# Engine rebalancing at both ends of the layer: parameter loads, square-root table warm-up, and the final gain multiply

A Trainium2 kernel in raw Bass, reviewed for correctness before it was run.

## The reference

~~~python
import math
import jax, jax.numpy as jnp
from jax import lax
import numpy as np
D_MODEL = 2048
BATCH = 1
SEQ = 256
DEPTH = 1
D_MIX = D_MODEL
D_CONV = D_MIX // 2
CONV_GROUPS = 16
CONV_WIDTH = 3
D_MLSTM = D_MIX - D_CONV
MLSTM_HEADS = 4
MLSTM_HEAD_DIM = D_MLSTM // MLSTM_HEADS
MLSTM_CHUNK = 64
N_KEYS = 128
N_EXPERTS = N_KEYS * N_KEYS
PEER_HEADS = 8
PEER_TOPK = 16
D_KEY = 256
PEER_BLOCK = 128
EPS = 1e-6
D_IN_PROJ = 3 * D_CONV + 4 * D_MLSTM + 2 * MLSTM_HEADS
kernel_name = "hymba_conv_mlstm_peer_layer"
def rmsnorm(x, g):
    xf = x.astype(jnp.float32)
    y = xf * lax.rsqrt(jnp.mean(xf * xf, axis=-1, keepdims=True) + EPS)
    return (y * g.astype(jnp.float32)).astype(x.dtype)
def short_conv_mixer(xin, gate_b, gate_c, conv_w):
    u = gate_c * xin
    seq = u.shape[1]
    up = jnp.pad(u, ((0, 0), (CONV_WIDTH - 1, 0), (0, 0)))
    y = conv_w[0] * up[:, 0:seq]
    for j in range(1, CONV_WIDTH):
        y = y + conv_w[j] * up[:, j:j + seq]
    return gate_b * y
def mlstm_chunkwise(q, k, v, i_pre, log_f):
    bsz, seq, nh, dh = q.shape
    nc = seq // MLSTM_CHUNK
    L = MLSTM_CHUNK
    def to_chunks(t):
        return t.reshape(bsz, nc, L, nh, dh).transpose(1, 0, 3, 2, 4)
    def gate_chunks(t):
        return t.reshape(bsz, nc, L, nh).transpose(1, 0, 3, 2)
    causal = jnp.tril(jnp.ones((L, L), dtype=bool))
    def step(carry, inp):
        C, n, m = carry
        qc, kc, vc, ic, fc = inp
        b = jnp.cumsum(fc, axis=-1)
        dmat = b[..., :, None] - b[..., None, :] + ic[..., None, :]
        dmat = jnp.where(causal, dmat, -jnp.inf)
        inter = b + m[..., None]
        m_loc = jnp.maximum(inter, jnp.max(dmat, axis=-1))
        sw = jnp.einsum('bhjd,bhld->bhjl', qc, kc) * jnp.exp(dmat - m_loc[..., None])
        ei = jnp.exp(inter - m_loc)
        num = ei[..., None] * jnp.einsum('bhvd,bhjd->bhjv', C, qc) + jnp.einsum('bhjl,bhlv->bhjv', sw, vc)
        nq = ei * jnp.einsum('bhd,bhjd->bhj', n, qc) + jnp.sum(sw, axis=-1)
        h = num / jnp.maximum(jnp.abs(nq), jnp.exp(-m_loc))[..., None]
        b_last = b[..., -1]
        g = b_last[..., None] - b + ic
        m_new = jnp.maximum(b_last + m, jnp.max(g, axis=-1))
        decay = jnp.exp(b_last + m - m_new)
        w = jnp.exp(g - m_new[..., None])
        C_new = decay[..., None, None] * C + jnp.einsum('bhl,bhlv,bhld->bhvd', w, vc, kc)
        n_new = decay[..., None] * n + jnp.einsum('bhl,bhld->bhd', w, kc)
        return (C_new, n_new, m_new), h
    init = (jnp.zeros((bsz, nh, dh, dh), jnp.float32),
            jnp.zeros((bsz, nh, dh), jnp.float32),
            jnp.zeros((bsz, nh), jnp.float32))
    _, h = lax.scan(step, init, (to_chunks(q), to_chunks(k), to_chunks(v),
                                 gate_chunks(i_pre), gate_chunks(log_f)))
    return h.transpose(1, 0, 3, 2, 4).reshape(bsz, seq, nh, dh)
def peer_ffn(xn, w_query, sub_keys_1, sub_keys_2, expert_u, expert_v):
    bsz, seq, d = xn.shape
    t = bsz * seq
    xf = xn.reshape(t, d)
    q = (xf @ w_query).reshape(t, PEER_HEADS, D_KEY)
    q1, q2 = q[..., :D_KEY // 2], q[..., D_KEY // 2:]
    s1 = jnp.einsum('thd,nd->thn', q1, sub_keys_1)
    s2 = jnp.einsum('thd,nd->thn', q2, sub_keys_2)
    v1, i1 = lax.top_k(s1, PEER_TOPK)
    v2, i2 = lax.top_k(s2, PEER_TOPK)
    cand = (v1[..., :, None] + v2[..., None, :]).reshape(t, PEER_HEADS, PEER_TOPK * PEER_TOPK)
    sc, ci = lax.top_k(cand, PEER_TOPK)
    a = ci // PEER_TOPK
    bsel = ci % PEER_TOPK
    idx = jnp.take_along_axis(i1, a, axis=-1) * N_KEYS + jnp.take_along_axis(i2, bsel, axis=-1)
    gate = jax.nn.softmax(sc.astype(jnp.float32), axis=-1).astype(xn.dtype)
    nb = t // PEER_BLOCK
    def block(args):
        xb, ib, gb = args
        u = jnp.take(expert_u, ib, axis=0)
        act = jax.nn.gelu(jnp.einsum('td,thkd->thk', xb, u), approximate=False)
        vv = jnp.take(expert_v, ib, axis=0)
        return jnp.einsum('thk,thkd->td', gb * act, vv)
    y = lax.map(block, (xf.reshape(nb, PEER_BLOCK, d),
                        idx.reshape(nb, PEER_BLOCK, PEER_HEADS, PEER_TOPK),
                        gate.reshape(nb, PEER_BLOCK, PEER_HEADS, PEER_TOPK)))
    return y.reshape(bsz, seq, d)
def setup_inputs(seed: int = 0) -> dict:
    key = jax.random.key(seed)
    ks = jax.random.split(key, 16)
    f32 = jnp.float32
    nrm = lambda k, shape, s: jax.random.normal(k, shape, f32) * s
    x = jax.random.normal(ks[0], (BATCH, SEQ, D_MODEL), f32)
    norm_mix_g = 1.0 + nrm(ks[1], (DEPTH, D_MODEL), 0.02)
    w_in = nrm(ks[2], (DEPTH, D_MODEL, D_IN_PROJ), D_MODEL ** -0.5)
    b_igate = nrm(ks[3], (DEPTH, MLSTM_HEADS), 0.1)
    b_fgate = jnp.linspace(3.0, 6.0, MLSTM_HEADS, dtype=f32)[None, :] + nrm(ks[4], (DEPTH, MLSTM_HEADS), 0.1)
    conv_w = nrm(ks[5], (DEPTH, CONV_WIDTH, D_CONV), CONV_WIDTH ** -0.5)
    mlstm_norm_g = 1.0 + nrm(ks[6], (DEPTH, D_MLSTM), 0.02)
    w_out = nrm(ks[7], (DEPTH, D_MIX, D_MODEL), D_MIX ** -0.5)
    norm_ffn_g = 1.0 + nrm(ks[8], (DEPTH, D_MODEL), 0.02)
    w_query = nrm(ks[9], (DEPTH, D_MODEL, PEER_HEADS * D_KEY), D_MODEL ** -0.5)
    sub_keys_1 = nrm(ks[10], (DEPTH, N_KEYS, D_KEY // 2), (D_KEY // 2) ** -0.5)
    sub_keys_2 = nrm(ks[11], (DEPTH, N_KEYS, D_KEY // 2), (D_KEY // 2) ** -0.5)
    expert_u = nrm(ks[12], (DEPTH, N_EXPERTS, D_MODEL), D_MODEL ** -0.5)
    expert_v = nrm(ks[13], (DEPTH, N_EXPERTS, D_MODEL), PEER_HEADS ** -0.5)
    norm_final_g = 1.0 + nrm(ks[14], (D_MODEL,), 0.02)
    return {"x": x, "norm_mix_g": norm_mix_g, "w_in": w_in, "b_igate": b_igate,
            "b_fgate": b_fgate, "conv_w": conv_w, "mlstm_norm_g": mlstm_norm_g,
            "w_out": w_out, "norm_ffn_g": norm_ffn_g, "w_query": w_query,
            "sub_keys_1": sub_keys_1, "sub_keys_2": sub_keys_2, "expert_u": expert_u,
            "expert_v": expert_v, "norm_final_g": norm_final_g}
def reference(x, norm_mix_g, w_in, b_igate, b_fgate, conv_w, mlstm_norm_g, w_out,
              norm_ffn_g, w_query, sub_keys_1, sub_keys_2, expert_u, expert_v, norm_final_g):
    bsz, seq, _ = x.shape
    split_points = [D_CONV, 2 * D_CONV, 3 * D_CONV,
                    3 * D_CONV + D_MLSTM, 3 * D_CONV + 2 * D_MLSTM,
                    3 * D_CONV + 3 * D_MLSTM, 3 * D_CONV + 4 * D_MLSTM,
                    3 * D_CONV + 4 * D_MLSTM + MLSTM_HEADS]
    for layer in range(DEPTH):
        xn = rmsnorm(x, norm_mix_g[layer])
        proj = xn @ w_in[layer]
        cx, cb, cc, q, k, v, o, ig, fg = jnp.split(proj, split_points, axis=-1)
        conv_out = short_conv_mixer(cx, cb, cc, conv_w[layer])
        shp = (bsz, seq, MLSTM_HEADS, MLSTM_HEAD_DIM)
        qf = q.reshape(shp).astype(jnp.float32)
        kf = k.reshape(shp).astype(jnp.float32) * (MLSTM_HEAD_DIM ** -0.5)
        vf = v.reshape(shp).astype(jnp.float32)
        i_pre = (ig + b_igate[layer]).astype(jnp.float32)
        log_f = jax.nn.log_sigmoid((fg + b_fgate[layer]).astype(jnp.float32))
        h = mlstm_chunkwise(qf, kf, vf, i_pre, log_f)
        h = h * lax.rsqrt(jnp.mean(h * h, axis=-1, keepdims=True) + EPS)
        h = h.reshape(bsz, seq, D_MLSTM) * mlstm_norm_g[layer].astype(jnp.float32)
        mlstm_out = (jax.nn.sigmoid(o.astype(jnp.float32)) * h).astype(x.dtype)
        mix = jnp.concatenate([conv_out, mlstm_out], axis=-1) @ w_out[layer]
        x = x + mix
        xn2 = rmsnorm(x, norm_ffn_g[layer])
        x = x + peer_ffn(xn2, w_query[layer], sub_keys_1[layer], sub_keys_2[layer],
                         expert_u[layer], expert_v[layer])
    return rmsnorm(x, norm_final_g)
_drawn_inputs = setup_inputs
def setup_inputs(seed=0):
    import zlib
    import numpy as np
    out = dict(_drawn_inputs(seed))
    spreads = {}
    factors = {'b_igate': 200.0, 'mlstm_norm_g': 11.384, 'norm_final_g': 21.516, 'norm_ffn_g': 11.915}
    for name, (base, spread) in spreads.items():
        noise = np.random.default_rng([zlib.crc32(name.encode()), seed]).standard_normal(out[name].shape)
        drawn = base * np.exp(spread * noise) if base else spread * noise
        out[name] = __import__('jax').numpy.asarray(drawn.astype(out[name].dtype))
    for name, factor in factors.items():
        out[name] = (out[name] * factor).astype(out[name].dtype)
    return out
~~~

## The kernel before

This version passed the check below.

Parts that the change does not touch are left out, as marked.

~~~python
from contextlib import ExitStack
import concourse.bass as bass
from concourse import mybir
ALU = mybir.AluOpType
ACT = mybir.ActivationFunctionType
AX_X = mybir.AxisListType.X
F32 = mybir.dt.float32
F32R = mybir.dt.float32r
BF16 = mybir.dt.bfloat16
U32 = mybir.dt.uint32
P = 128
EPS = 1e-6
LOWEST = -3.4028234663852886e38
def hybrid_layer(nc, x, norm_mix_g, w_in, b_igate, b_fgate, conv_w, mlstm_norm_g, w_out, norm_ffn_g,
                 w_query, sub_keys_1, sub_keys_2, expert_u, expert_v, norm_final_g, out):
    T, D = x.shape[1], x.shape[2]
    TT = T // P
    C = D // P
    NH = b_igate.shape[1]
    DC = conv_w.shape[2]
    DM = mlstm_norm_g.shape[1]
    DH = DM // NH
    NK, DK = sub_keys_1.shape[1], sub_keys_1.shape[2]
    NE = expert_u.shape[1]
    TILES = NE // P
    PH = w_query.shape[2] // (2 * DK)
    TOPK = 16
    PICKS = PH * TOPK
    UW = 1024
    UC = UW // P
    GATES = 2 * NH
    assert (T, D, TILES, PICKS, NK, DK) == (256, 2048, 128, 128, 128, 128) and DC == DM == UW
    RAWS = 4
    GU = 2
    PASSES_IN = ["q", "k", "v", "cx", "cc", "cb", "o"]
    CX, CC, CB, O = range(3, 7)
    MIX = 8
    COLUMN = {"cx": 0, "cb": DC, "cc": 2 * DC, "q": 3 * DC, "k": 3 * DC + DM, "v": 3 * DC + 2 * DM,
              "o": 3 * DC + 3 * DM}
    NIN = len(PASSES_IN)
    PASSES = NIN + 4
    NPU = GU + C * PASSES
    NUU = 2 * TILES
    TB = T // 4
    PICK_TILES, GATE_TILES = 26, TB // 2
    REST0 = PICK_TILES + GATE_TILES
    REST = TILES - REST0
# ... lines 48 to 74 left out
    with ExitStack() as ctx:
        def sb(name, shape, dt=F32):
            return ctx.enter_context(nc.sbuf_tensor(name, shape, dt))
        def sem(name):
            return ctx.enter_context(nc.semaphore(name))
        x_kept = nc.dram_tensor("x_kept", (2, D, T), F32, kind="Internal").ap()
        x1_kept = nc.dram_tensor("x1_kept", (P, TT * D), F32, kind="Internal").ap()
        A = sb("A", [P, TILES * T])
# ... lines 83 to 103 left out
        COLS = 2 * C + UC + 3 * UC
# ... lines 105 to 167 left out
        WORK_END = at
# ... lines 169 to 180 left out
        assert at <= NIN * UC * T and PICK_TILES * T <= 8192
        x1_back = A[:, 0:TT * D].rearrange("p (a d) -> p a d", a=TT)
        g_final = A[:, TT * D:TT * D + D]
        y_out = A[:, TT * D + D:2 * TT * D + D].rearrange("p (a d) -> p a d", a=TT)
        spare = A[:, 2 * TT * D + D:3 * TT * D + D].rearrange("p (a d) -> p a d", a=TT)
        FREED = (2 * TT * D + D) // T + 2
        ps = ctx.enter_context(nc.psum_tensor("ps", [P, 8, 512], F32))
        flat = ps[:, :, :].rearrange("p b n -> p (b n)")
        chunks16 = flat.rearrange("p (c t) -> p c t", t=T)
        natural = flat.rearrange("p (a d) -> p a d", a=TT)
        back = flat[:, 2048:4096].rearrange("p (a d) -> p a d", a=TT)
        raw_landed = [sem(f"raw_landed{i}") for i in range(RAWS)]
        x_landed = [sem(f"x_landed{i}") for i in range(2 * TT)]
        mix_gain_landed, small_landed, keys_landed = (sem("mix_gain_landed"), sem("small_landed"),
                                                      sem("keys_landed"))
        cols_turned, cols_ready = sem("cols_turned"), sem("cols_ready")
        constants, masks = sem("constants"), sem("masks")
        squares_done, mean_done, root_done, rstd_done = (sem("squares_done"), sem("mean_done"),
                                                         sem("root_done"), sem("rstd_done"))
        newton, scaled, scaled_act, inv_ready, turned, hi_taken, lo_taken = (
            sem("newton"), sem("scaled"), sem("scaled_act"), sem("inv_ready"), sem("turned"), sem("hi_taken"),
            sem("lo_taken"))
        warm = sem("warm")
        half_out_act, half_out_dve = sem("half_out_act"), sem("half_out_dve")
        hi_split, lo_split, unit_done, pass_out = (sem("hi_split"), sem("lo_split"), sem("unit_done"),
                                                   sem("pass_out"))
        gates_out, gate_step_pe, gate_step_act, gate_step_dve = (
            sem("gates_out"), sem("gate_step_pe"), sem("gate_step_act"), sem("gate_step_dve"))
        v_turned, v_ready, qk_done, expo_in, expo_out, sw_half, sw_ready, pv_done = (
            sem("v_turned"), sem("v_ready"), sem("qk_done"), sem("expo_in"), sem("expo_out"),
            sem("sw_half"), sem("sw_ready"), sem("pv_done"))
        den_ready, h_scaled, h_squared, h_rstd, h_ready, h_turned = (
            sem("den_ready"), sem("h_scaled"), sem("h_squared"), sem("h_rstd"), sem("h_ready"), sem("h_turned"))
        h_out, conv_step, mix_ready = sem("h_out"), sem("conv_step"), sem("mix_ready")
        mixo_turned, x1_ready, x1_stored = sem("mixo_turned"), sem("x1_ready"), sem("x1_stored")
        keys_turned, keysT_ready, s_done, s_copied = (sem("keys_turned"), sem("keysT_ready"),
                                                      sem("s_done"), sem("s_copied"))
        top_step, soft_in, soft_out, found_ready, found_turned, picks_ready = (
# ... lines 219 to 228 left out
        ah_ready, al_ready, vh_split, vl_split, v_done = (
            sem("ah_ready"), sem("al_ready"), sem("vh_split"), sem("vl_split"), sem("v_done"))
        tail_landed, x2_ready, out_stored = sem("tail_landed"), sem("x2_ready"), sem("out_stored")
        out_ready = [sem(f"out_ready{a}") for a in range(TT)]
        HEADS = range(NH)
        QK_BANK = (6, 7, 4, 5)
        NORM_MIX, NORM_FFN, NORM_FINAL = range(3)
        MS, ROOT, INV, TMP = (stat[:, TT * i:TT * (i + 1)] for i in range(4))
        HN = TT * NH
        NQ, DEN, HSS, HMS, HROOT, HINV, HTMP = (stat[:, 8 + HN * i:8 + HN * (i + 1)] for i in range(7))
        NSQ = (2, 3, 2)
        SQ_PARTS = (((0, UW), (UW, 2 * UW)), ((0, UW), (UW, UW + 512), (UW + 512, 2 * UW)), ((0, UW), (UW, 2 * UW)))
        SQ0 = (0, NSQ[0] * TT, (NSQ[0] + NSQ[1]) * TT)
        sums = lambda r: ssq[:, 0:TT * NSQ[r]].rearrange("p (a n) -> p a n", a=TT)
        with nc.Block() as block:
            @block.sync
            def _(sp):
# ... lines 246 to 282 left out
                for half in range(2):
                    sp.wait_ge(u_done, 2 * REST0 - 1 + half)
                    cs = slice(half * UC, (half + 1) * UC)
                    for n, xx in enumerate((xh3, xl3)):
                        for b in range(B4):
                            sp.dma_start(xx[b * Q32:(b + 1) * Q32, cs, :].bitcast(F32),
                                         x_kept[n].rearrange("(b c q) t -> b q c t", b=B4, q=Q32)[b, :, cs, :])\
                                .then_inc(x_ordered[half], 16)
                with sp.Fori(1, REST // 2) as it:
# ... lines 292 to 298 left out
                for n in range(RAWS):
                    sp.wait_ge(dve_turned, 2 * REST - (2 if n < 2 else 0))
                    sp.dma_start(raw[:, slot_of(NPU + n), :], v_rows[:, n // 2, (n % 2) * UW:(n % 2 + 1) * UW])\
                        .then_inc(raw_landed[slot_of(NPU + n)], 16)
# ... lines 303 to 308 left out
                for h in range(2):
                    for a in range(TT):
                        sp.wait_ge(out_ready[a], h + 1)
                        sp.dma_start(out2[:, a, h * UW:(h + 1) * UW], y_out[:, a, h * UW:(h + 1) * UW])\
                            .then_inc(out_stored, 16)
                sp.wait_ge(out_stored, 16 * TT * 2)
            @block.gpsimd
            def _(pool):
                def first_part(b, tokens, made, free):
                    pool.wait_ge(hot_j_ready, made)
                    if free is not None:
                        pool.wait_ge(gate_block, free)
                    nc.gpsimd.tensor_tensor(hot[:, b, 1, :, :], hot_j[:, :, :],
                                            picks[:, 2, tokens].unsqueeze(2).broadcast_to([P, 4, P]), ALU.mult)                        .then_inc(hot_ready, 1)
                def gelu_to_A(i, b, ready):
                    pool.wait_ge(gelu_done, ready)
                    nc.gpsimd.tensor_tensor(A3[:, i, :], act_out[:, b, :], A3[:, i, :], ALU.mult).then_inc(gated, 1)
                pool.memset(ident[:, :], 0.0).then_inc(constants, 1)
                pool.iota(iota[:, :], [[1, P]], base=0, channel_multiplier=0,
                          allow_small_or_imprecise_dtypes=True).then_inc(constants, 1)
                pool.wait_ge(constants, 2)
                pool.affine_select(out=ident[:, :], in_=ident[:, :], compare_op=ALU.not_equal, fill=1.0,
                                   base=0, pattern=[[-1, P]], channel_multiplier=1).then_inc(constants, 1)
                pool.memset(causal, 1.0).then_inc(masks, 1)
                pool.memset(select, 0.0).then_inc(masks, 1)
                pool.wait_ge(masks, 2)
                for c0 in (0, 2 * P):
                    pool.affine_select(out=causal[:, c0:c0 + P], in_=causal[:, c0:c0 + P], compare_op=ALU.is_ge,
                                       fill=0.0, base=0, pattern=[[1, P]], channel_multiplier=-1)\
                        .then_inc(masks, 1)
                pool.affine_select(out=select, in_=select, compare_op=ALU.not_equal, fill=1.0, base=0,
                                   pattern=[[-1, NH], [0, P]], channel_multiplier=1).then_inc(masks, 1)
                pool.wait_ge(x1_ready, 3 * TT)
                for n in range(4):
                    cs = slice(n * UW, (n + 1) * UW)
                    pool.dma_start(x1_kept[:, cs], x_res.rearrange("p a d -> p (a d)")[:, cs]).then_inc(x1_stored, 16)
                    pool.wait_ge(x1_stored, 16 * (n + 1))
                pool.wait_ge(lo_taken, C + MIX + C)
                for n in range(8):
                    cs = slice(n % 4 * 4, n % 4 * 4 + 4)
                    pool.dma_start(x_kept[n // 4].rearrange("(c p) t -> p c t", p=P)[:, cs, :],
                                   (xh3, xl3)[n // 4][:, cs, :].bitcast(F32)).then_inc(x_kept_sem, 16)
                    pool.wait_ge(x_kept_sem, 16 * (n + 1))
                pool.wait_ge(s_copied, 2 * TT)
# ... lines 353 to 356 left out
                pool.wait_ge(picks_ready, 1)
                first_part(0, slice(0, 4), 1, None)
                for a, b in ((8192, NIN * UC * T), (NIN * UC * T + 2 * TT * D + TT * PH * 256, WORK_END)):
                    pool.memset(A[:, a:b], 1.0).then_inc(ones_set, 1)
                for g in range(1, 4):
                    first_part(g % 2, slice(4 * g, 4 * g + 4), g + 1, g - 1 if g >= 2 else None)
                with pool.Fori(1, TB // 4) as it:
                    for j in range(4):
                        first_part(j % 2, bass.ds(it * 16 + 4 * j, 4), it * 4 + (j + 1), it * 4 + (j - 1))
                pool.wait_ge(gate_applied, TB)
                with pool.Fori(0, REST // 2) as it:
                    gelu_to_A(bass.ds(it * 2 + (REST0 - 1), 1), 1, it * 2 + REST0)
                    gelu_to_A(bass.ds(it * 2 + REST0, 1), 0, it * 2 + (REST0 + 1))
                gelu_to_A(TILES - 1, 1, TILES)
                pool.wait_ge(al_ready, FREED)
                for n in range(4):
                    cs = slice(n * UW, (n + 1) * UW)
                    pool.dma_start(x1_back.rearrange("p a d -> p (a d)")[:, cs], x1_kept[:, cs])\
                        .then_inc(tail_landed, 16)
                    pool.wait_ge(tail_landed, 16 * (n + 1))
                pool.dma_start(g_final, norm_final_g.rearrange("(o d) -> o d", o=1).broadcast_to([P, D]))\
                    .then_inc(tail_landed, 16)
            @block.tensor
            def _(pe):
                def turn_x(round_no):
                    if round_no == NORM_MIX:
                        pe.wait_ge(mix_gain_landed, 16)
                        nc.tensor.transpose(ps[:, 7, 0:C], col_rows[0:C, :], ident[0:C, 0:C]).then_inc(cols_turned, 1)
                    for c in range(C):
                        if c == 0:
                            pe.wait_ge(scaled, 3 * round_no + TT)
                        elif c == UC:
                            pe.wait_ge(scaled, 3 * round_no + TT + 1)
                            pe.wait_ge(scaled_act, round_no + 1)
                        elif c == C - 2 and round_no == NORM_MIX:
                            pe.wait_ge(cols_ready, 1)
                        for a in range(TT):
                            last = nc.tensor.transpose(chunks16[:, c, a * P:(a + 1) * P],
# ... lines 395 to 397 left out
                def project(p, k0=0, k1=C):
                    acc = flat[:, half_of(p) * 2048:(half_of(p) + 1) * 2048]
                    def unit(u_wait, k, j, first):
# ... lines 401 to 407 left out
                        last.then_inc(unit_done, 1)
                    step = 4 if k0 % 4 == 0 and k1 % 4 == 0 and k1 - k0 > 4 else 2
                    if k0 == 0:
                        if 2 <= p < NIN + 2:
# ... lines 412 to 417 left out
                    if k1 - k0 == step:
                        for j in range(step):
                            unit(unit0(p) + k0 + j + 1, k0 + j, j, False)
                    else:
                        with pe.Fori(k0 // step, k1 // step) as it:
                            for j in range(step):
# ... lines 424 to 449 left out
                last.then_inc(gate_step_pe, 1)
                pe.wait_ge(small_landed, 16 * 7)
                nc.tensor.transpose(ps[:, 0, T:T + COLS], col_rows, ident[0:COLS, 0:COLS]).then_inc(cols_turned, 1)
                turn_v(0)
                project(CX, 6, 8)
# ... lines 455 to 568 left out
                def turn_unit(j, landed, free):
# ... lines 570 to 578 left out
                    last.then_inc(u_turned, 1)
                def score_unit(j, ready, free, bank0=4):
                    pe.wait_ge(ul_split, ready)
                    if free is not None:
                        pe.wait_ge(gelu_done, free)
# ... lines 584 to 628 left out
                def gate_body(it, first):
                    for j in range(4):
                        turn_and_score(j, it, 2 * PICK_TILES)
                        if not (first and j == 0):
                            if first and j == 1:
                                pe.wait_ge(picks_ready, 1)
                            gate_tokens((j - 1) % 2, it * 4 + j, None if first and j < 3 else it * 4 + (j - 2))
                gate_body(0, True)
                with pe.Fori(1, TB // 4) as it:
# ... lines 638 to 646 left out
                with pe.Fori(1, REST // 2) as it:
                    for j in range(4):
                        score_unit(j, it * 4 + (2 * REST0 + j + 1),
                                   it * 2 + (REST0 + j // 2 - 1) if j % 2 == 0 else None, 6)
                def sum_unit(j, v_ok, a_ok, first):
                    pe.wait_ge(vl_split, v_ok)
# ... lines 653 to 657 left out
                            for q in range(UW // 512):
                                last = nc.tensor.matmul(
                                    ps[:, a * 4 + half * 2 + q, :], aa[:, s, a * P:(a + 1) * P],
                                    vv[:, v, q * 512:(q + 1) * 512], start=first and n == 0, stop=False,
                                    skip_group_check=True)
                    last.then_inc(v_done, 1)
                for n in range(RAWS):
                    if n == 1:
                        pe.wait_ge(gelu_done, TILES)
                    sum_unit(n, n + 1, n // 2 + 1, n < 2)
                with pe.Fori(1, NUU // RAWS) as it:
                    for j in range(RAWS):
                        sum_unit(j, it * RAWS + (j + 1), it * 2 + (j // 2 + 1), False)
            @block.scalar
            def _(act):
                row = 0
                for v in (norm_mix_g[0], norm_ffn_g[0], mlstm_norm_g[0], conv_w[0, 0], conv_w[0, 1], conv_w[0, 2]):
                    n = v.shape[0] // P
                    act.dma_start(col_rows[row:row + n, :], v.rearrange("(c p) -> c p", p=P))\
                        .then_inc(small_landed if row else mix_gain_landed, 16)
                    row += n
                act.dma_start(bias_i[:, :], b_igate.rearrange("o h -> h o")).then_inc(small_landed, 16)
                act.dma_start(bias_f[:, :], b_fgate.rearrange("o h -> h o")).then_inc(small_landed, 16)
                def squares(src, junk, r, a, n):
                    c0, c1 = SQ_PARTS[r][n]
                    nc.scalar.activation(junk[:, a, c0:c1], src[:, a, c0:c1], ACT.Square,
                                         accum_out=sums(r)[:, a, n:n + 1]).then_inc(squares_done, 1)
                warmed = [0]
                def warm_root():
                    act.wait_ge(warm, warmed[0] + 1)
                    nc.scalar.activation(ssq[:, 7:8], ssq[:, 7:8], ACT.Sqrt).then_inc(warm, 1)
                    warmed[0] += 1
                def root(r):
                    act.wait_ge(mean_done, r + 1)
                    nc.scalar.activation(ROOT, MS, ACT.Sqrt).then_inc(root_done, 1)
                def scale_last(r):
                    act.wait_ge(inv_ready, r + 1)
                    nc.scalar.activation(xs[:, TT - 1, UW:2 * UW], x_res[:, TT - 1, UW:2 * UW], ACT.Copy,
# ... lines 696 to 774 left out
                def mixed_hi(m):
                    act.wait_ge(mix_ready, m // 2 + 1 if m < MIX // 2 else m - MIX // 4 + 1)
                    act.wait_ge(unit_done, unit0(O) + (UC if m < MIX // 2 else C))
                    nc.scalar.activation(xh3[:, 2 * m:2 * m + 2, :], mixT[:, 2 * m:2 * m + 2, :], ACT.Copy)\
                        .then_inc(hi_taken, 1)
# ... lines 780 to 843 left out
                hi_to(NIN, 0, 2)
                evacuate_half(O, 0, proj["o"], func=ACT.Sigmoid)
                hi_to(NIN, 2, 3)
                evacuate_half(O, 1, proj["o"], func=ACT.Sigmoid)
                hi_to(NIN, 3, 5)
                mixed_hi(4)
                mixed_hi(5)
                hi_to(NIN, 5, 6)
                mixed_hi(6)
                mixed_hi(7)
                hi_to(NIN, 6, 16)
                hi_to(NIN + 1, 0, 5)
                evacuate_half(NIN, 0, mixoT)
                hi_to(NIN + 1, 5, 6)
                evacuate_half(NIN, 1, mixoT)
                hi_to(NIN + 1, 6, 10)
                for a in range(TT):
                    act.wait_ge(x1_ready, a + 1)
                    squares(x_res, xs, NORM_FFN, a, 0)
                    hi_to(NIN + 1, 10 + a, 11 + a)
                for s, k in enumerate((sub_keys_1, sub_keys_2)):
                    act.dma_start(keys[:, s, :], k[0]).then_inc(keys_landed, 16)
                hi_to(NIN + 1, 12, 16)
                hi_to(NIN + 2, 0, 1)
                evacuate_half(NIN + 1, 0, mixoT[:, UC:2 * UC, :], done=half_out_act)
                hi_to(NIN + 2, 1, 2)
                warm_root()
                for n in range(1, NSQ[NORM_FFN]):
                    for a in range(TT):
                        act.wait_ge(x1_ready, n * TT + a + 1)
                        squares(x_res, xs, NORM_FFN, a, n)
                root(NORM_FFN)
                scale_last(NORM_FFN)
                act.wait_ge(cols_ready, 2)
                take_hi(g_ffn, NORM_FFN)
                hi_to(NIN + 2, 2, 4)
                pass_hi_rest(NIN + 2)
                hi_to(NIN + 3, 0, 5)
                evacuate_half(NIN + 2, 0, qT)
                hi_to(NIN + 3, 5, 6)
                evacuate_half(NIN + 2, 1, qT)
                hi_to(NIN + 3, 6, 8)
# ... lines 886 to 924 left out
                SOFT = PICK_TILES // 2 - 4
# ... lines 926 to 928 left out
                pick_bodies(SOFT, PICK_TILES // 2)
                def hot_parts(b, token, ready, free):
                    act.wait_ge(hot_j_ready, ready)
                    if free is not None:
                        act.wait_ge(gate_block, free)
# ... lines 934 to 951 left out
                with act.Fori(1, TB // 4) as it:
                    gate_body(it, False)
                def hi_of_turned(j, ready, free):
                    act.wait_ge(dve_turned, ready)
                    act.wait_ge(u_done, free)
                    nc.scalar.activation(
# ... lines 958 to 960 left out
                def rest_body(it, first):
                    for j in range(4):
                        n = 2 * REST0 + j
                        hi_of_turned(j, it * 4 + (j + 1), it * 4 + (n - 1))
                        if j % 2 == 1:
                            b = (j // 2 - 1) % 2
                            gelu_into(act_out[:, b, :], b, it * 4 + (n - 1), it * 2 + (GATE_TILES + j // 2 - 2),
                                      4 if first and j == 1 else 6)
                rest_body(0, True)
                with act.Fori(1, REST // 2) as it:
# ... lines 971 to 988 left out
                for n in range(2, RAWS):
                    v_hi_of(n, landed_at(NPU + n), None)
                act.wait_ge(gated, TILES - PICK_TILES)
                with act.Fori(1, NUU // RAWS) as it:
                    for j in range(RAWS):
                        if j % 2 == 0:
                            a_hi_of(bass.ds(it * 2 + j // 2, 1), j // 2, it * RAWS + (j - 2))
                        v_hi_of(j, it * 16 + landed_at(NPU + j), it * RAWS + (j - 3))
                warm_root()
                for n in range(NSQ[NORM_FINAL]):
                    for a in range(TT):
                        act.wait_ge(x2_ready, n * TT + a + 1)
                        squares(x1_back, spare, NORM_FINAL, a, n)
                root(NORM_FINAL)
                act.wait_ge(inv_ready, NORM_FINAL + 1)
                act.wait_ge(scaled, 3 * NORM_FINAL + 2 * TT)
                for h in range(2):
                    cs = slice(h * UW, (h + 1) * UW)
                    nc.scalar.activation(y_out[:, 1, cs], y_out[:, 1, cs], ACT.Copy, scale=INV[:, 1:2])\
                        .then_inc(out_ready[1], 1)
            @block.vector
            def _(dve):
                newtons = [0]
                def chain(ins):
                    newtons[0] += 1
                    ins.then_inc(newton, 1)
                    dve.wait_ge(newton, newtons[0])
                def inverse_root(ms, root, inv, tmp):
                    chain(nc.vector.reciprocal(inv, root))
                    chain(nc.vector.scalar_tensor_tensor(out=tmp, in0=inv, scalar=-0.5, in1=inv, op0=ALU.mult,
                                                         op1=ALU.mult))
                    chain(nc.vector.tensor_tensor(tmp, tmp, ms, ALU.mult))
                    chain(nc.vector.scalar_tensor_tensor(out=inv, in0=tmp, scalar=1.5, in1=inv, op0=ALU.add,
                                                         op1=ALU.mult))
                def rstd(r, meanwhile=None):
                    dve.wait_ge(squares_done, SQ0[r] + TT * NSQ[r])
                    chain(nc.vector.tensor_reduce(TMP, sums(r), AX_X, ALU.add))
                    nc.vector.tensor_scalar(MS, TMP, 1.0 / D, EPS, ALU.mult, ALU.add).then_inc(mean_done, 1)
                    if meanwhile is not None:
                        meanwhile()
# ... lines 1029 to 1032 left out
                def scale_x():
                    for a, h in ((0, 0), (1, 0), (0, 1)):
                        nc.vector.tensor_scalar(xs[:, a, h * UW:(h + 1) * UW], x_res[:, a, h * UW:(h + 1) * UW],
                                                INV[:, a:a + 1], None, ALU.mult).then_inc(scaled, 1)
                def take_lo(gain, hi_before, c0=0, c1=C):
                    for c in range(c0, c1):
                        if c % 2 == 0:
                            dve.wait_ge(hi_taken, hi_before + c + 2)
                        nc.vector.scalar_tensor_tensor(out=xl3[:, c, :], in0=chunks16[:, c, :],
                                                       scalar=gain[:, c:c + 1], in1=xh3[:, c, :].bitcast(F32),
                                                       op0=ALU.mult, op1=ALU.subtract).then_inc(lo_taken, 1)
                def lo_unit(ready, j, n0):
                    dve.wait_ge(hi_split, ready)
                    nc.vector.tensor_tensor(w_lo[:, (n0 + j) % 2, :], raw[:, slot_of(n0 + j), :],
                                            w_hi[:, (n0 + j) % 2, :].bitcast(F32), ALU.subtract)\
                        .then_inc(lo_split, 1)
                def pass_lo(p):
                    for j in range(RAWS):
                        lo_unit(unit0(p) + j + 1, j, unit0(p))
                    with dve.Fori(1, C // RAWS) as it:
                        for j in range(RAWS):
                            lo_unit(it * RAWS + (unit0(p) + j + 1), j, unit0(p))
                nc.vector.memset(ssq[:, 7:8], 1.0).then_inc(warm, 1)
                nc.vector.memset(v_nat[:, :, :, DH:DH + 1], 1.0).then_inc(v_ready, 1)
                rstd(NORM_MIX)
# ... lines 1058 to 1067 left out
                R = lambda n: rows[0:NH, n, :]
# ... lines 1069 to 1078 left out
                def mask(h):
                    dve.wait_ge(expo_out, h + 1)
                    nc.vector.tensor_tensor(sw[:, h, :], sw[:, h, :], causal, ALU.mult).then_inc(sw_half, 1)
                def weights(h):
                    dve.wait_ge(sw_half, h + 1)
# ... lines 1084 to 1094 left out
                def normalise_h(jt):
                    for h in HEADS:
                        g = jt * NH + h
                        nc.vector.tensor_scalar(h_nat[:, jt, h, :], h_nat[:, jt, h, :], HINV[:, g:g + 1], None,
                                                ALU.mult).then_inc(h_ready, 1)
                u = proj["cx"]
                conv_steps = [0]
# ... lines 1102 to 1128 left out
                def output_gate(m):
                    nc.vector.tensor_tensor(mixT[:, 2 * m:2 * m + 2, :], mixT[:, 2 * m:2 * m + 2, :],
                                            proj["o"][:, 2 * m - UC:2 * m - UC + 2, :], ALU.mult).then_inc(mix_ready, 1)
                def mixed_lo(m):
                    dve.wait_ge(hi_taken, C + m + 1)
                    nc.vector.tensor_tensor(xl3[:, 2 * m:2 * m + 2, :], mixT[:, 2 * m:2 * m + 2, :],
                                            xh3[:, 2 * m:2 * m + 2, :].bitcast(F32), ALU.subtract).then_inc(lo_taken, 1)
                lo_to(CX, 0, 10)
                dve.wait_ge(small_landed, 16 * 7)
                dve.wait_ge(gate_step_pe, 2)
                gate_chain(nc.vector.tensor_scalar(R(0), ps[0:NH, 1, 0:T], bias_i[:, 0:1], None, ALU.add))
# ... lines 1140 to 1201 left out
                dve.wait_ge(h_squared, HN)
                nc.vector.tensor_scalar(HMS, HSS, 1.0 / DH, EPS, ALU.mult, ALU.add).then_inc(h_rstd, 1)
                conv(0, 0, 3)
                lo_to(O, 0, 1)
# ... lines 1206 to 1307 left out
                best_places(6, 7)
                def u_lo(j, ready):
                    dve.wait_ge(uh_split, ready)
                    nc.vector.tensor_tensor(w_lo[:, j % 2, :], flat[:, (j % 2) * UW:(j % 2 + 1) * UW],
                                            w_hi[:, j % 2, :].bitcast(F32), ALU.subtract).then_inc(ul_split, 1)
# ... lines 1313 to 1388 left out
                def hot_i_of(b, tokens, free):
                    if free is not None:
                        dve.wait_ge(gate_block, free)
                    nc.vector.tensor_tensor(hot[:, b, 0, :, :], iota[:, :].unsqueeze(1).broadcast_to([P, 4, P]),
                                            picks[:, 0, tokens].unsqueeze(2).broadcast_to([P, 4, P]),
                                            ALU.is_equal).then_inc(hot_i_ready, 1)
                def apply_group(b, tokens, ready, applied, n_gated):
                    dve.wait_ge(gate_block, ready)
                    if applied is not None:
                        dve.wait_ge(gate_applied, applied)
                    if n_gated is not None:
                        dve.wait_ge(gated, n_gated)
                    nc.vector.tensor_tensor(A3[:, :, tokens], ps[:, 6 + b, :].rearrange("p (t i) -> p i t", t=4),
                                            A3[:, :, tokens], ALU.mult).then_inc(gate_applied, 1)
                def apply_gelu(i, b, ready, applied):
                    dve.wait_ge(gelu_done, ready)
                    if applied is not None:
                        dve.wait_ge(gate_applied, applied)
                    nc.vector.tensor_tensor(A3[:, i, :], act_out[:, b, :], A3[:, i, :], ALU.mult).then_inc(gated, 1)
                def gate_body(it, first, final):
                    for j in range(4):
# ... lines 1410 to 1428 left out
                def turn_unit(j, landed, free):
# ... lines 1430 to 1437 left out
                    nc.vector.transpose(turned_u[:, j % 2, :].rearrange("p (e f) -> p e f", e=B4),
                                        u[:, :, (j % 2) * half:(j % 2 + 1) * half]).then_inc(dve_turned, 1)
                def lo_of_turned(j, ready):
                    dve.wait_ge(uh_split, ready)
                    nc.vector.tensor_tensor(
                        w_lo[:, j % 2, :].rearrange("p (c e q) -> p c e q", e=B4, q=Q32),
# ... lines 1444 to 1447 left out
                turn_unit(0, tile_landed_at(REST0), None)
                apply_group(0, slice(T - 8, T - 4), TB - 1, TB - 2, GATE_TILES - 1)
                apply_group(1, slice(T - 4, T), TB, TB - 1, GATE_TILES - 1)
                with dve.Fori(0, REST // 2 - 1) as it:
                    for j in range(4):
# ... lines 1453 to 1455 left out
                for j in range(4):
# ... lines 1457 to 1459 left out
                    lo_of_turned(j, n + 1)
                def a_lo_of(i, s, ready):
                    dve.wait_ge(ah_ready, ready)
                    nc.vector.tensor_tensor(a_lo[:, s, :], A3[:, i, :], a_hi[:, s, :].bitcast(F32), ALU.subtract)\
                        .then_inc(al_ready, 1)
                def v_lo_of(j, ready):
                    dve.wait_ge(vh_split, ready)
                    nc.vector.tensor_tensor(v_lo[:, j, :], raw[:, slot_of(NPU + j), :], v_hi[:, j, :].bitcast(F32),
                                            ALU.subtract).then_inc(vl_split, 1)
                for n in range(RAWS):
                    if n % 2 == 0:
                        a_lo_of(n // 2, n // 2, n // 2 + 1)
                    v_lo_of(n, n + 1)
                with dve.Fori(1, NUU // RAWS) as it:
                    for j in range(RAWS):
                        if j % 2 == 0:
                            a_lo_of(bass.ds(it * 2 + j // 2, 1), j // 2, it * 2 + (j // 2 + 1))
                        v_lo_of(j, it * RAWS + (j + 1))
                def x2_times_gain(a, cs, ready):
                    dve.wait_ge(x2_ready, ready)
                    nc.vector.tensor_tensor(y_out[:, a, cs], x1_back[:, a, cs], g_final[:, cs], ALU.mult)\
                        .then_inc(scaled, 1)
                dve.wait_ge(tail_landed, 16 * 5)
                for h in range(2):
                    cs = slice(h * UW, (h + 1) * UW)
                    dve.wait_ge(v_done, NUU - 1 + h)
                    for a in range(TT):
                        nc.vector.tensor_tensor(x1_back[:, a, cs], natural[:, a, cs], x1_back[:, a, cs], ALU.add)\
                            .then_inc(x2_ready, 1)
                    for a in range(TT - h):
                        x2_times_gain(a, cs, h * TT + a + 1)
                rstd(NORM_FINAL, lambda: x2_times_gain(1, slice(UW, 2 * UW), 2 * TT))
                dve.wait_ge(scaled, 3 * NORM_FINAL + 2 * TT)
                for h in range(2):
                    cs = slice(h * UW, (h + 1) * UW)
                    nc.vector.tensor_scalar(y_out[:, 0, cs], y_out[:, 0, cs], INV[:, 0:1], None, ALU.mult)\
                        .then_inc(out_ready[0], 1)
_INS = ["x", "norm_mix_g", "w_in", "b_igate", "b_fgate", "conv_w", "mlstm_norm_g", "w_out", "norm_ffn_g",
        "w_query", "sub_keys_1", "sub_keys_2", "expert_u", "expert_v", "norm_final_g"]
def kernel(**inputs):
    import numpy as _np
    import concourse.bacc as _bacc
    from concourse import mybir as _mybir
    from concourse.bass_utils import run_bass_kernel_spmd as _run
    nc = _bacc.Bacc("TRN2", target_bir_lowering=False, num_devices=1)
    arrays, args = {}, []
    for name in _INS:
        a = _np.ascontiguousarray(inputs[name])
        arrays[f"in_{name}_dram"] = a
        args.append(nc.dram_tensor(f"in_{name}_dram", a.shape, _mybir.dt.from_np(a.dtype), kind="ExternalInput").ap())
    out = nc.dram_tensor("out_dram", inputs["x"].shape, _mybir.dt.float32, kind="ExternalOutput").ap()
# ... lines 1511 to 1514 left out
~~~

## The change

The change takes work off the busy queues at the start and end of the kernel. The small parameter loads move from the scalar queue to the GpSimd queue, so the scalar engine issues only the first norm gain before it starts computing. The square-root table is warmed earlier in the FFN norm. In the tail, GpSimd multiplies the first column half by the final gain while the vector engine takes the second half, with a new semaphore `scaled_pool` reporting the GpSimd share.

~~~diff
--- before.py
+++ after.py
@@ -199,9 +199,9 @@
                                                          sem("root_done"), sem("rstd_done"))
         newton, scaled, scaled_act, inv_ready, turned, hi_taken, lo_taken = (
             sem("newton"), sem("scaled"), sem("scaled_act"), sem("inv_ready"), sem("turned"), sem("hi_taken"),
             sem("lo_taken"))
-        warm = sem("warm")
+        warm, scaled_pool = sem("warm"), sem("scaled_pool")
         half_out_act, half_out_dve = sem("half_out_act"), sem("half_out_dve")
         hi_split, lo_split, unit_done, pass_out = (sem("hi_split"), sem("lo_split"), sem("unit_done"),
                                                    sem("pass_out"))
         gates_out, gate_step_pe, gate_step_act, gate_step_dve = (
@@ -328,8 +328,16 @@
                           allow_small_or_imprecise_dtypes=True).then_inc(constants, 1)
                 pool.wait_ge(constants, 2)
                 pool.affine_select(out=ident[:, :], in_=ident[:, :], compare_op=ALU.not_equal, fill=1.0,
                                    base=0, pattern=[[-1, P]], channel_multiplier=1).then_inc(constants, 1)
+                row = C
+                for v in (norm_ffn_g[0], mlstm_norm_g[0], conv_w[0, 0], conv_w[0, 1], conv_w[0, 2]):
+                    n = v.shape[0] // P
+                    pool.dma_start(col_rows[row:row + n, :], v.rearrange("(c p) -> c p", p=P))\
+                        .then_inc(small_landed, 16)
+                    row += n
+                pool.dma_start(bias_i[:, :], b_igate.rearrange("o h -> h o")).then_inc(small_landed, 16)
+                pool.dma_start(bias_f[:, :], b_fgate.rearrange("o h -> h o")).then_inc(small_landed, 16)
                 pool.memset(causal, 1.0).then_inc(masks, 1)
                 pool.memset(select, 0.0).then_inc(masks, 1)
                 pool.wait_ge(masks, 2)
                 for c0 in (0, 2 * P):
@@ -375,8 +383,13 @@
                         .then_inc(tail_landed, 16)
                     pool.wait_ge(tail_landed, 16 * (n + 1))
                 pool.dma_start(g_final, norm_final_g.rearrange("(o d) -> o d", o=1).broadcast_to([P, D]))\
                     .then_inc(tail_landed, 16)
+                pool.wait_ge(tail_landed, 16 * 5)
+                for a in range(TT):
+                    pool.wait_ge(x2_ready, a + 1)
+                    nc.gpsimd.tensor_tensor(y_out[:, a, 0:UW], x1_back[:, a, 0:UW], g_final[:, 0:UW], ALU.mult)\
+                        .then_inc(scaled_pool, 1)
             @block.tensor
             def _(pe):
                 def turn_x(round_no):
                     if round_no == NORM_MIX:
@@ -669,16 +682,10 @@
                     for j in range(RAWS):
                         sum_unit(j, it * RAWS + (j + 1), it * 2 + (j // 2 + 1), False)
             @block.scalar
             def _(act):
-                row = 0
-                for v in (norm_mix_g[0], norm_ffn_g[0], mlstm_norm_g[0], conv_w[0, 0], conv_w[0, 1], conv_w[0, 2]):
-                    n = v.shape[0] // P
-                    act.dma_start(col_rows[row:row + n, :], v.rearrange("(c p) -> c p", p=P))\
-                        .then_inc(small_landed if row else mix_gain_landed, 16)
-                    row += n
-                act.dma_start(bias_i[:, :], b_igate.rearrange("o h -> h o")).then_inc(small_landed, 16)
-                act.dma_start(bias_f[:, :], b_fgate.rearrange("o h -> h o")).then_inc(small_landed, 16)
+                act.dma_start(col_rows[0:C, :], norm_mix_g[0].rearrange("(c p) -> c p", p=P))\
+                    .then_inc(mix_gain_landed, 16)
                 def squares(src, junk, r, a, n):
                     c0, c1 = SQ_PARTS[r][n]
                     nc.scalar.activation(junk[:, a, c0:c1], src[:, a, c0:c1], ACT.Square,
                                          accum_out=sums(r)[:, a, n:n + 1]).then_inc(squares_done, 1)
@@ -855,9 +862,11 @@
                 hi_to(NIN + 1, 0, 5)
                 evacuate_half(NIN, 0, mixoT)
                 hi_to(NIN + 1, 5, 6)
                 evacuate_half(NIN, 1, mixoT)
-                hi_to(NIN + 1, 6, 10)
+                hi_to(NIN + 1, 6, 9)
+                warm_root()
+                hi_to(NIN + 1, 9, 10)
                 for a in range(TT):
                     act.wait_ge(x1_ready, a + 1)
                     squares(x_res, xs, NORM_FFN, a, 0)
                     hi_to(NIN + 1, 10 + a, 11 + a)
@@ -866,9 +875,8 @@
                 hi_to(NIN + 1, 12, 16)
                 hi_to(NIN + 2, 0, 1)
                 evacuate_half(NIN + 1, 0, mixoT[:, UC:2 * UC, :], done=half_out_act)
                 hi_to(NIN + 2, 1, 2)
-                warm_root()
                 for n in range(1, NSQ[NORM_FFN]):
                     for a in range(TT):
                         act.wait_ge(x1_ready, n * TT + a + 1)
                         squares(x_res, xs, NORM_FFN, a, n)
@@ -1000,9 +1008,10 @@
                         act.wait_ge(x2_ready, n * TT + a + 1)
                         squares(x1_back, spare, NORM_FINAL, a, n)
                 root(NORM_FINAL)
                 act.wait_ge(inv_ready, NORM_FINAL + 1)
-                act.wait_ge(scaled, 3 * NORM_FINAL + 2 * TT)
+                act.wait_ge(scaled, 3 * NORM_FINAL + TT)
+                act.wait_ge(scaled_pool, TT)
                 for h in range(2):
                     cs = slice(h * UW, (h + 1) * UW)
                     nc.scalar.activation(y_out[:, 1, cs], y_out[:, 1, cs], ACT.Copy, scale=INV[:, 1:2])\
                         .then_inc(out_ready[1], 1)
@@ -1474,10 +1483,11 @@
                     for j in range(RAWS):
                         if j % 2 == 0:
                             a_lo_of(bass.ds(it * 2 + j // 2, 1), j // 2, it * 2 + (j // 2 + 1))
                         v_lo_of(j, it * RAWS + (j + 1))
-                def x2_times_gain(a, cs, ready):
-                    dve.wait_ge(x2_ready, ready)
+                def x2_times_gain(a):
+                    cs = slice(UW, 2 * UW)
+                    dve.wait_ge(x2_ready, TT + a + 1)
                     nc.vector.tensor_tensor(y_out[:, a, cs], x1_back[:, a, cs], g_final[:, cs], ALU.mult)\
                         .then_inc(scaled, 1)
                 dve.wait_ge(tail_landed, 16 * 5)
                 for h in range(2):
@@ -1485,12 +1495,12 @@
                     dve.wait_ge(v_done, NUU - 1 + h)
                     for a in range(TT):
                         nc.vector.tensor_tensor(x1_back[:, a, cs], natural[:, a, cs], x1_back[:, a, cs], ALU.add)\
                             .then_inc(x2_ready, 1)
-                    for a in range(TT - h):
-                        x2_times_gain(a, cs, h * TT + a + 1)
-                rstd(NORM_FINAL, lambda: x2_times_gain(1, slice(UW, 2 * UW), 2 * TT))
-                dve.wait_ge(scaled, 3 * NORM_FINAL + 2 * TT)
+                x2_times_gain(0)
+                rstd(NORM_FINAL, lambda: x2_times_gain(1))
+                dve.wait_ge(scaled, 3 * NORM_FINAL + TT)
+                dve.wait_ge(scaled_pool, 1)
                 for h in range(2):
                     cs = slice(h * UW, (h + 1) * UW)
                     nc.vector.tensor_scalar(y_out[:, 0, cs], y_out[:, 0, cs], INV[:, 0:1], None, ALU.mult)\
                         .then_inc(out_ready[0], 1)
~~~

## The check

The check is the build for the chip, then a run in the instruction-level simulator with its race detector on. The run must end, and the outputs must be finite and agree with the reference within bounds. The ways it can end:

A. it passes
B. a data race: two accesses to the same memory (SBUF, PSUM or DRAM) that nothing orders, a PSUM bank conflict among them
C. a semaphore race: a wait that different increments can meet, or an increment or clear that is not ordered with a wait and can change what the wait sees
D. deadlock or hang: instructions wait on each other for ever, whether the build finds the cycle, the simulator stops, or the run times out
E. NaN or inf turns up in an output or on the way
F. wrong values: finite, but they differ from the reference by more than the check allows
G. a read of memory that was never written or still holds another tile's data, or an access out of bounds
H. the build refuses the kernel: no space, an operand or instruction that the hardware rules do not allow, or a check of the builder such as low-precision accumulation
I. the chip stops the program with an error

## The review, before the run

**Tail, the riskiest part.** `y_out` now has two first writers. GpSimd writes `y_out[:, a, 0:UW]` and VectorE writes `y_out[:, a, UW:2*UW]`, which are disjoint columns.

- **GpSimd inputs.** `x1_back[:, a, 0:UW]` is finished by the VectorE add that raises `x2_ready`. Its increments come in the order (h0,a0), (h0,a1), (h1,a0), (h1,a1), giving 1, 2, 3, 4. `pool.wait_ge(x2_ready, a + 1)` therefore asks for exactly the right add. `g_final` is covered by `pool.wait_ge(tail_landed, 16 * 5)`, and five DMAs feed that semaphore.
- **GpSimd output.** `y_out` is `A[:, 6144:10240]`, tiles 24 to 39. GpSimd has already passed `al_ready >= FREED`, and FREED = 10240/256 + 2 = 42. The `x2_ready` wait also follows `v_done >= 255` on VectorE. Every earlier reader of those tiles, including ScalarE's high split through `ah_ready`, is ordered before the write. `spare` starts at 10240 and does not overlap.
- **VectorE second half.** `x2_times_gain(a)` waits for `TT + a + 1`, which is 3 or 4 and matches the h = 1 adds. The add for h = 1 touches columns GpSimd does not read.
- **Count on `scaled`.** Two rounds of `scale_x` give 6, and the two second-half multiplies give 8. Both final waits ask for `3 * NORM_FINAL + TT` = 8. The second multiply sits in `rstd`'s `meanwhile`, ahead of the VectorE wait, so VectorE does not block itself.
- **Count on `scaled_pool`.** Only GpSimd raises it, to 1 and then 2. VectorE rescales a = 0 in place and waits for 1. ScalarE rescales a = 1 and waits for `TT` = 2. Output DMAs still wait on `out_ready`, which follows those rescales.
- **Cycle.** VectorE needs `tail_landed` 80, and GpSimd issues all five DMAs before it waits for `x2_ready`. No loop of waits exists.
- **PSUM.** At `v_done >= 255` half 0 (banks 0, 1, 4, 5) is complete, while the last unit writes banks 2, 3, 6, 7. The h = 1 add waits for 256. GpSimd touches only SBUF.

**Parameter loads.** The GpSimd loop starts at `row = C` = 16 and loads 16 + 8 + 3·8 rows, ending at 64 = `COLS`. That is five loads plus two biases, so `small_landed` reaches 16·7, the value the visible PE and VectorE waits use. Sharing one semaphore among DMAs in flight is safe when the wait is for the full total. Rows 0 to 15 stay on `mix_gain_landed`, which PE waits for before the later full transpose.

The loads depend on nothing later in the GpSimd stream, so they cannot close a cycle. They come to about 56 short rows, far from any descriptor limit. They are plain same-dtype copies, which the GpSimd queue accepts. ScalarE's own reads of the biases, if any, lie in omitted lines, but issuing a DMA never ordered its completion, so those reads already needed a semaphore.

**Warm-up.** `warm_root` uses `ssq[:, 7:8]`; the sums use at most columns 0 to 5. The number and order of its calls are unchanged, so `warm` still counts correctly. Splitting `hi_to(NIN + 1, 6, 10)` into 6–9 and 9–10 keeps the same units in order. Odd bounds already appear elsewhere, as in `hi_to(NIN, 2, 3)`.

**Build and numerics.** GpSimd already runs fp32 multiplies in this kernel. All operands are `[P, 1024]` fp32 starting at partition 0. The product order `(x2 * g) * inv` is unchanged. One extra semaphore should fit.

**Least trust:** the relocated small loads, because the placement of `col_rows` and the biases and any further `small_landed` wait are in omitted lines. The tail's changed lines are all visible.

Chances: A 90, B 3, C 2, D 1, E 0.5, F 1, G 1, H 1, I 0.5.

Forecast: A.

## The result

The version passed the check.

## Which parts matter

Each of these was run through the same check:

- the change without its part at lines 332 to 379 (from `pool.memset(causal, 1.0).then_inc(masks, 1)`) of the kernel before: deadlocked ("DeadlockException: Deadlock detected! / simulate(): machine quiescent with 45 timeline(s) still parked — deadlock: /   core 0 I-2054: parked on DeviceAcquire { device: Engine { engine: PE, component: WAIT_STAGE }, role: OTHER, parts: DeviceParts { mask: 65535, mode: 0 } }")
- the change without its part at lines 673 to 680 (from `row = 0`) of the kernel before: failed with a data race ("RaceCondition: Single-core race (core 0) / WRITE(A) without proper synchronization with prior op WRITE(A) that updates small_landed to 16, but this WRITE only waited on small_landed >= 0. Both are SDMA packets (numbered per (queue, engine) ring, over the whole run, in the order their producers registered them): prior is packets on HWDGE queue of Activation (qActDynamicHW) engines 0,1,2,3,4,5,6,7,8,9,10,11,12,13,14,15 (#1 on engine 0); current is packets on SWDGE queue 0 (qPoolDynamic) engines 0,1,2,3,4,5,6,7,8,9,10,11,12,13,14,15 (#0 on engine 0): differ")
- the change without its part at lines 1478 to 1492 (from `def x2_times_gain(a, cs, ready):`) of the kernel before: failed with a data race ("RaceCondition: Single-core race (core 0) / WRITE(A) without proper synchronization with prior op WRITE(A) which is DVE instruction #1666, but this WRITE is only synchronized with DVE instructions through #1664. / Prior Instruction I-8619 : DVE TensorTensor wait:S[x2_ready]>=1 out=[dt.float32@A_set+6144:[[32768, 128], [1, 1024]]] in=[dt.float32@A_set:[[32768, 128], [1, 1024]], dt.float32@A_set+4096:[[32768, 128], [1, 1024]]] op=AluOpType.mult  update:S[scaled]++1")

## Why

**The riskiest place is the split of `y_out`.** GpSimd now writes `y_out[:, a, 0:UW]`, and VectorE writes only `cs = slice(UW, 2 * UW)`. The columns are disjoint, so the two first writers need no order between them.

A run bears on this point. With the part from `def x2_times_gain(a, cs, ready):` left out, the check reported a data race on a prior DVE TensorTensor with `out=[dt.float32@A_set+6144:[[32768, 128], [1, 1024]]]`. Offset 6144 is `TT*D + D`, which is the start of `y_out`. The 1024 columns are its first half for a = 0.

The numbers fit. The old VectorE code issues two adds and then that multiply. The message says the later write was synchronized only two instructions back. That is the first add, which raises `x2_ready` to 1, and GpSimd waits for `pool.wait_ge(x2_ready, a + 1)`. The printed text stops before naming the later writer, so GpSimd is an inference.

**Inputs of the GpSimd multiply.** VectorE raises `x2_ready` in the order (h0,a0), (h0,a1), (h1,a0), (h1,a1). Values 1 and 2 are therefore the two first-half adds, and `TT + a + 1` gives 3 and 4 for the second half. `pool.wait_ge(tail_landed, 16 * 5)` covers the four `x1_back` loads and `g_final`. An add order with h inside a would have broken these values; not run.

**Readers of the product.** `scaled` now ends at 6 + 2 = 8, and both final waits were lowered to `3 * NORM_FINAL + TT` = 8. The old value, 10, could no longer be reached, so leaving either wait unchanged should hang; not run on its own. The GpSimd share is ordered by `dve.wait_ge(scaled_pool, 1)` for row block 0 and `act.wait_ge(scaled_pool, TT)` for row block 1. Asking ScalarE for 1 instead of 2 would leave its in-place rescale of a = 1 unordered with the second GpSimd multiply; not run.

**The parameter loads.** They had to leave ScalarE and arrive on GpSimd together. With the ScalarE part (from `row = 0`) left out, both queues loaded the small parameters. The check reported a WRITE/WRITE race between a packet on `qActDynamicHW` and one on `qPoolDynamic`, with `small_landed` in the message.

With the GpSimd part (lines 332 to 379) left out, the run deadlocked. In the code shown, that version has no increment of `small_landed` left. PE has `pe.wait_ge(small_landed, 16 * 7)` before its later transposes, and VectorE has the same wait. By the code shown, the 112 never arrives. The message names PE as parked but no semaphore. That part also holds the `scaled_pool` increments, so the run does not separate the two, though the `small_landed` waits stand much earlier in the code.

In the full change the counts close. Rows 16 to 63 come from five loads, two biases follow, and 7 · 16 = 112. `mix_gain_landed` still covers rows 0 to 15.

**The warm-up move.** `hi_to(NIN + 1, 6, 9)` followed by `9, 10` issues the same units, and `warm_root()` touches only `ssq[:, 7:8]` while the sums use at most six columns. No run leaves this move out. The evidence does not settle whether any part of the change saves time, and the bodies of `hi_to` and parts of the gate path are among the lines left out.

## On a chip

The pass says nothing about speed on a chip. By the Trainium skill's "SBUF — State Buffer", a VectorE instruction with two SBUF inputs contends with a GpSimd instruction that reads SBUF, and the later one blocks fully, so the tail multiplies that now run beside VectorE may wait on each other. Whether the rebalancing gains time there is not run.

## The review in hindsight

The forecast was right. The step that decided it was the tail: "`y_out` now has two first writers", followed by the disjoint columns, the `x2_ready` values 1 to 4, and the totals of 8 on `scaled` and 2 on `scaled_pool`. The run with the old VectorE part put back raced at `A_set+6144`, the offset the review had derived for `y_out`.

The count "`small_landed` reaches 16·7" was also sound. The two runs that leave out one side of that move fail by a missing increment (read from the code; the message names no semaphore) and by a double write, and a recount would show both.

The place named as least trustworthy, "the relocated small loads", held as well. The review gave its reason honestly, since the remaining uses lie in omitted lines. No real flaw appears.

## What to carry to other kernels

When work moves from one engine to another, check both ends of the move. If the old copy stays, two engines may write the same bytes with nothing between them; if the new copy is missing, waits may ask for increments that never come. The runs here showed a race for the first and a deadlock for the second. Recount every semaphore the moved instructions raised, and give each reader of the moved output a wait on the new producer.
